# A change to a kernel

A Trainium2 kernel in raw Bass. Each change is traced through the code before it is run; then its result is given, and at the end why.

## The inputs

From the reference program:

~~~python
D_MODEL = 2048
BATCH = 1
SEQ = 256
DEPTH = 1
CHUNK = 64
NORM_EPS = 1e-6
RWKV_HEAD_DIM = 64
RWKV_HEADS = D_MODEL // RWKV_HEAD_DIM
RWKV_DECAY_LORA = 96
RWKV_AAA_LORA = 96
RWKV_GATE_LORA = 256
RWKV_GN_EPS = 64e-5
GDN_HEAD_DIM = 128
GDN_HEADS = D_MODEL // GDN_HEAD_DIM
GDN_CONV = 4
D_FF = -(-8 * D_MODEL // (3 * 256)) * 256
RWKV_SPLITS = (D_MODEL, D_MODEL, D_MODEL, RWKV_DECAY_LORA, RWKV_AAA_LORA, RWKV_GATE_LORA)
RWKV_COLS = sum(RWKV_SPLITS)
IN_SPLITS = (RWKV_COLS, 3 * D_MODEL, D_MODEL, GDN_HEADS, GDN_HEADS, D_MODEL, D_MODEL)
IN_COLS = sum(IN_SPLITS)
kernel_name = 'hybrid_rwkv7_gdn_sandwich_block'
_drawn_inputs = setup_inputs
def setup_inputs(seed: int = 0) -> dict:
    key = jax.random.key(seed)
    ks = jax.random.split(key, 26)
    L, D = DEPTH, D_MODEL
    nrm = lambda kk, shape, s: s * jax.random.normal(kk, shape, jnp.float32)
    gain = lambda kk, shape: 1.0 + nrm(kk, shape, 0.05)
    dt = jnp.exp(jax.random.uniform(ks[21], (L, GDN_HEADS), jnp.float32, math.log(1e-3), math.log(1e-1)))
    return {
        'x': nrm(ks[0], (BATCH, SEQ, D), 1.0),
        'norm_mix_pre': gain(ks[1], (L, D)),
        'norm_mix_post': gain(ks[2], (L, D)),
        'norm_ffn_pre': gain(ks[3], (L, D)),
        'norm_ffn_post': gain(ks[4], (L, D)),
        'w_in': nrm(ks[5], (L, D, IN_COLS), D ** -0.5),
        'rwkv_mix': jax.random.uniform(ks[6], (L, RWKV_COLS), jnp.float32),
        'rwkv_w0': jnp.linspace(-5.0, 1.0, D, dtype=jnp.float32)[None, :] + nrm(ks[7], (L, D), 0.1),
        'rwkv_w2': nrm(ks[8], (L, RWKV_DECAY_LORA, D), 0.1 * RWKV_DECAY_LORA ** -0.5),
        'rwkv_a0': nrm(ks[9], (L, D), 0.1),
        'rwkv_a2': nrm(ks[10], (L, RWKV_AAA_LORA, D), 0.1 * RWKV_AAA_LORA ** -0.5),
        'rwkv_g2': nrm(ks[11], (L, RWKV_GATE_LORA, D), RWKV_GATE_LORA ** -0.5),
        'rwkv_k_k': 0.85 + nrm(ks[12], (L, D), 0.05),
        'rwkv_k_a': gain(ks[13], (L, D)),
        'rwkv_r_k': nrm(ks[14], (L, RWKV_HEADS, RWKV_HEAD_DIM), 0.1),
        'rwkv_ln_w': gain(ks[15], (L, D)),
        'rwkv_ln_b': nrm(ks[16], (L, D), 0.02),
        'gdn_conv_w': nrm(ks[17], (L, GDN_CONV, 3 * D), GDN_CONV ** -0.5),
        'gdn_a_log': jnp.log(jax.random.uniform(ks[18], (L, GDN_HEADS), jnp.float32, 1.0, 16.0)),
        'gdn_dt_bias': dt + jnp.log(-jnp.expm1(-dt)),
        'gdn_norm_w': gain(ks[19], (L, GDN_HEAD_DIM)),
        'w_out': nrm(ks[20], (L, D, D), D ** -0.5),
        'ffn_w_gate': nrm(ks[22], (L, D, D_FF), D ** -0.5),
        'ffn_w_up': nrm(ks[23], (L, D, D_FF), D ** -0.5),
        'ffn_w_down': nrm(ks[24], (L, D_FF, D), D_FF ** -0.5),
    }
def setup_inputs(seed=0):
    import zlib
    import numpy as np
    out = dict(_drawn_inputs(seed))
    spreads = {}
    factors = {'rwkv_w2': 8.0, 'rwkv_k_k': 4.411, 'rwkv_ln_b': 5.102}
    for name, (base, spread) in spreads.items():
        noise = np.random.default_rng([zlib.crc32(name.encode()), seed]).standard_normal(out[name].shape)
        drawn = base * np.exp(spread * noise) if base else spread * noise
        out[name] = jnp.asarray(drawn.astype(out[name].dtype))
    for name, factor in factors.items():
        out[name] = (out[name] * factor).astype(out[name].dtype)
    return out
~~~

## The kernel

This version passes the check below. Parts that the changes do not touch are left out, as marked.

~~~python
from contextlib import ExitStack
import math
import numpy as np
import concourse.bass as bass
from concourse import mybir
F32 = mybir.dt.float32
F32R = mybir.dt.float32r
I32 = mybir.dt.int32
ALU = mybir.AluOpType
ACT = mybir.ActivationFunctionType
AX = mybir.AxisListType
P = 128
D = 2048
T = 256
NT = T // P
KC = D // P
NU = D // P
CH = 64
# ... lines 19 to 29 left out
NORM_EPS = 1e-6
GN_EPS = 64e-5
KAPPA = math.exp(-0.5)
PW = 384
QU = 24
QL = 16
LW = 480
OW = (344, 344, 344, 344, 336, 336)
OAT = (0, 344, 688, 1032, 1376, 1712)
OP = len(OW)
OG = 7
OQ = OG * OP
QALL = QL + QU * NU
QBUF = 4
# ... lines 44 to 47 left out
NORM1, NORM2 = 14, 15
OMM, OKA, HW0, HA0 = 22, 25, 26, 27
NPAR = 28
class Steps:
    def __init__(self, sem, names):
        self.sem, self.names, self.n, self.next = sem, list(names), len(names), 0
        assert len(set(names)) == len(names)
    def at(self, name):
        assert self.names[self.next] == name, (name, self.names[self.next])
        self.next = (self.next + 1) % self.n
        return 1
    def after(self, name, unit=0, lag=0):
        return unit * self.n + (self.names.index(name) + 1 - lag * self.n)
    def step(self, name, ins):
        ins.then_inc(self.sem, self.at(name))
def rsqrt_names(tag):
    return [f"{tag}{i}" for i in range(11)]
def rsqrt(nc, dve, done, tag, unit, y, v, t, lag=0):
    names = iter(rsqrt_names(tag))
    def step(ins):
        name = next(names)
        done.step(name, ins)
        dve.wait_ge(done.sem, done.after(name, unit, lag))
    step(nc.vector.tensor_scalar(y.bitcast(I32), v.bitcast(I32), -0.5, 1597463007.0, ALU.mult, ALU.add))
    step(nc.vector.tensor_scalar(v, v, -0.5, None, ALU.mult))
    for _ in range(3):
        step(nc.vector.tensor_tensor(t, y, y, ALU.mult))
        step(nc.vector.tensor_tensor(t, t, v, ALU.mult))
        step(nc.vector.scalar_tensor_tensor(y, t, 1.5, y, ALU.add, ALU.mult))
def build(nc, a, out):
    with ExitStack() as ctx:
        def sb(name, shape, dt=F32, c=ctx):
            return c.enter_context(nc.sbuf_tensor(name, shape, dt))
        def sem(name):
            return ctx.enter_context(nc.semaphore(name))
        ps = ctx.enter_context(nc.psum_tensor("ps", [P, 8, 512], F32))
        xh = sb("xh", [P, KC, T], F32R)
        xl = sb("xl", [P, KC, T], F32R)
        ident = sb("ident", [P, P])
        par = sb("par", [P, NPAR, NU])
        par2 = par[:].rearrange("p a b -> p (a b)")
        keep = sb("keep", [P, KC, T])
        mixT = keep
        stage = sb("stage", [P, 3 * 8 * PW])
        hi_all = sb("hi_all", [P, QBUF * 2 * PW], F32R)
        lo_all = sb("lo_all", [P, QBUF * 2 * PW], F32R)
        early = sb("early", [P, 3 * D])
# ... lines 95 to 100 stand in the diff
        rows_in = sem("rows_in")
        tiles = sem("tiles")
        x_in = [sem(f"x_in{i}") for i in range(2)]
        masks_made = sem("masks_made")
        hi_ready, lo_ready = sem("hi_ready"), sem("lo_ready")
        quantum_done, pass_out = sem("quantum_done"), sem("pass_out")
# ... lines 107 to 115 left out
        hi, lo = ([x[:, 2 * PW * i:2 * PW * (i + 1)].rearrange("p (k n) -> p k n", k=2) for i in range(QBUF)]
# ... lines 117 to 172 left out
        def product(o, kc, t, high, low):
            xs = slice(t * P, (t + 1) * P)
# ... lines 175 to 177 left out
        def project(pe, u, q):
# ... lines 179 to 181 left out
            pe.wait_ge(lo_ready, count(u, q + 1))
# ... lines 183 to 185 left out
            last.then_inc(quantum_done, 1)
        def project_lora(pe, q):
            pe.wait_ge(lo_ready, count(None, q + 1))
            for t in range(NT):
                last = product(ps[:, 4 + t, 0:LW], q, t, split_of(hi, None, q), split_of(lo, None, q))
            last.then_inc(quantum_done, 1)
        def take_out(act, u, j):
            act.wait_ge(quantum_done, count(u, 8 * (j + 1)))
            for t in range(NT):
                last = nc.scalar.activation(pu[:, t, (j % 3) * PW:(j % 3 + 1) * PW], ps[:, 6 + t, 0:PW], ACT.Copy)
            last.then_inc(pass_out, 1)
# ... lines 197 to 203 stand in the diff
        def out_pass(n):
            return n // OG if n < OQ else n - OQ
        def out_columns(n):
            p = out_pass(n)
            return slice(OAT[p], OAT[p] + OW[p])
# ... lines 209 to 219 left out
        def out_quantum(n):
# ... lines 221 to 225 left out
            at = c.start - (OAT[4] if n >= OQ + 4 else 0)
            return tile[:, :, at:at + c.stop - c.start]
        def load_out_weights(sp):
            for j in range(2 * OP + 2):
                sp.wait_ge(lo_ready, QALL + out_last(j - 3) + 1 if j >= 3 else 24 * (NU - 1) + (4 * (10 + j) - 8))
                to = out_raw(j)
                if j < 2 * OP:
                    k0, cs = 8 * (j % 2), slice(OAT[j // 2], OAT[j // 2] + OW[j // 2])
# ... lines 234 to 256 left out
        def out_pe(pe, n, bank, kc0, first):
            pe.wait_ge(lo_ready, QALL + n + 1)
            w = OW[out_pass(n)]
            for k in range(2):
                kc = kc0 + k
                for t in range(NT):
                    xs, o = slice(t * P, (t + 1) * P), ps[:, bank + t, 0:w]
# ... lines 264 to 281 left out
        def take_part(act, p):
            act.wait_ge(quantum_done, QALL + OG * (p + 1))
            b = part_bank(p)
            nc.scalar.activation(part[:, :, OAT[p]:OAT[p] + OW[p]], ps[:, b:b + NT, 0:OW[p]], ACT.Copy).then_inc(pass_out, 1)
        def mix_hi(act, g):
            act.wait_ge(quantum_done, count(NU - 1, 17 + g))
            nc.scalar.activation(xh[:, 2 * g:2 * g + 2, :], mixT[:, 2 * g:2 * g + 2, :], ACT.Copy).then_inc(mixed_hi, 1)
        def mix_lo(dve, g):
            dve.wait_ge(mixed_hi, g + 1)
            nc.vector.tensor_tensor(xl[:, 2 * g:2 * g + 2, :], mixT[:, 2 * g:2 * g + 2, :],
                                    xh[:, 2 * g:2 * g + 2, :].bitcast(F32), ALU.subtract).then_inc(mixed_lo, 1)
        def out_sum_dve(dve, p):
            dve.wait_ge(quantum_done, QALL + OQ + p + 1)
# ... lines 295 to 300 stand in the diff
                if p + t:
                    act.wait_ge(out_square, NT * p + t)
                nc.scalar.activation(junk_out[:, 0:OW[p]], part[:, t, OAT[p]:OAT[p] + OW[p]], ACT.Square,
                                     accum_out=ssy[:, t, p:p + 1]).then_inc(out_square, 1)
        G8 = range(KC // 2)
        pre_dve = Steps(sem("pre_dve"), ["par", "var0"] + rsqrt_names("rs0_") + ["xs0", "var1"] + rsqrt_names("rs1_") + ["xs1"]
                        + [f"lo{g}" for g in G8]
                        + ["omm", "oka", "hw0", "ha0", "lomm0", "lomm1", "lomm2", "lomm3", "gnw"]
                        + ["shift0", "shift1", "shift2", "shift3", "tlg", "beta", "y", "ymax", "yabs", "sp", "g"])
# ... lines 310 to 341 stand in the diff
        lnw = mb("lnw", [P, P])
        lnb = mb("lnb", [P, P])
        def load_lora(eng, u):
            eng.dma_start(w2s[:], a["rwkv_w2"][0][:, bass.ds(u * P, P)]).then_inc(lora_in, 16)
            eng.dma_start(a2s[:], a["rwkv_a2"][0][:, bass.ds(u * P, P)]).then_inc(lora_in, 16)
        def load_gate(eng, u):
            g2 = a["rwkv_g2"][0].rearrange("(k p) n -> p k n", p=P)
            eng.dma_start(g2s[:], g2[:, :, bass.ds(u * P, P)]).then_inc(gate_in, 16)
        def load_lnw(eng, u):
            eng.dma_start(lnw[:], a["rwkv_ln_w"][0][bass.ds(u * P, P)].partition_broadcast(P)).then_inc(lnw_in, 16)
        def load_lnb(eng, u):
            eng.dma_start(lnb[:], a["rwkv_ln_b"][0][bass.ds(u * P, P)].partition_broadcast(P)).then_inc(lnb_in, 16)
        N_SMALL = 7
        N_ROWS = 14
        with ExitStack() as c1:
            def tb(name, shape, dt=F32):
                return sb(name, shape, dt, c1)
            xt = tb("xt", [P, NT, D])
            junk = tb("junk", [P, D])
            prow = [tb(f"prow{i}", [P, P]) for i in range(3)]
            ss = tb("ss", [P, NT])
# ... lines 363 to 456 left out
                            act.wait_ge(A.sem, A.after("ss0"))
# ... lines 458 to 512 left out
                    def step(name, ins):
                        D_.step(name, ins)
                        dve.wait_ge(D_.sem, D_.after(name))
                    dve.wait_ge(Pe.sem, Pe.after("par"))
                    step("par", nc.vector.tensor_copy(par2[:, 0:352], ps[:, 7, 0:352]))
# ... lines 518 to 561 left out
                    step("sp", nc.vector.scalar_tensor_tensor(sp2[:], sp2[:], 0.0, sp1[:], ALU.max, ALU.add))
# ... lines 563 to 575 left out
                    pe.wait_ge(D_.sem, D_.after("xs1"))
# ... lines 577 to 591 left out
        with ExitStack() as c2:
            def tb(name, shape, dt=F32):
                return sb(name, shape, dt, c2)
# ... lines 595 to 601 left out
            rkv, qkv, sq = rows_of(0, 3), rows_of(3, 3), rows_of(6, 3)
# ... lines 603 to 614 left out
            wlast = tb("wlast", [P, T // CH])
# ... lines 616 to 630 stand in the diff
            yc = tb("yc", [P, 6, BK // 2])
# ... lines 632 to 673 left out
            E, A, V, G = (Steps(m, names) for m, names in zip(front_sem, (pe_names, act_names, dve_names, pool_names)))
# ... lines 675 to 689 left out
                def after(steps, name):
                    wait(pe, steps, name, u, lag)
# ... lines 692 to 758 left out
                def after(steps, name):
                    wait(pe, steps, name, u)
# ... lines 761 to 946 left out
            def mix_act(act, u, prev, more):
# ... lines 948 to 963 left out
                def after(steps, name):
                    wait(act, steps, name, u)
# ... lines 966 to 1062 left out
                for b, even in enumerate(QUADS[0::2]):
                    fn(f"xf{b}", xt_[even, :, QUADS[1]], ps[even, 2, T:T + 6 * BK].rearrange("p (a j) -> p a j", a=6),
                       scale=-1.0)
# ... lines 1066 to 1070 left out
            def finish_act(act, u):
# ... lines 1072 to 1081 left out
                squares_act(act, u, 0)
                fill(OQ + QBUF - n_at[0])
# ... lines 1084 to 1089 stand in the diff
            def ts_v(steps, name, o, x, s1, s2, op0, op1=ALU.bypass):
                if s2 is None:
# ... lines 1092 to 1094 left out
            def stv_v(steps, name, o, x, s, y, op0=ALU.mult, op1=ALU.add):
# ... lines 1096 to 1099 left out
                def after(steps, name):
                    wait(dve, steps, name, u, lag)
# ... lines 1102 to 1123 left out
                def after(steps, name):
                    wait(dve, steps, name, u, lag)
                def done(name):
                    after(VB, name)
# ... lines 1128 to 1184 left out
                def after(steps, name):
                    wait(dve, steps, name, u)
                def done(name):
                    after(V, name)
# ... lines 1189 to 1340 left out
            def finish_dve(dve, u):
# ... lines 1342 to 1353 left out
                fill(OQ + QBUF - n_at[0])
                turn_dve(dve, u, 0)
                fill(1)
                for p in range(OP):
# ... lines 1358 to 1363 stand in the diff
                wait(pool, VB, "r10", u, lag)
                tt_g(GB, "on", oo[:], oo[:], rs[:, 4:6].unsqueeze(2).to_broadcast([P, NT, P]))
                wait(pool, GB, "on", u, lag)
                tt_g(GB, "onw", oo[:], oo[:], gnw[:].unsqueeze(1).to_broadcast([P, NT, P]))
# ... lines 1368 to 1370 left out
                def after(steps, name):
                    wait(pool, steps, name, u)
# ... lines 1373 to 1405 left out
            with nc.Block() as block:
                @block.sync
                def _(sp):
                    for u in range(1, NU):
                        load_unit_weights(sp, u)
                    load_out_weights(sp)
                    wait(sp, V, "xi", NU - 1)
                    wait(sp, E, "g", NU - 1)
# ... lines 1414 to 1419 stand in the diff
                        nc.gpsimd.memset(tile[:], 0.0)
                    mix_pool(pool, 0, False)
                    for u in range(1, NU):
                        mix_pool(pool, u, True)
                    output_pool(pool, NU - 1, 0)
                @block.scalar
                def _(act):
                    mix_act(act, 0, False, True)
                    for u in range(1, NU - 1):
                        mix_act(act, u, True, True)
                    mix_act(act, NU - 1, True, False)
                    finish_act(act, NU - 1)
                @block.vector
                def _(dve):
                    mix_dve(dve, 0, False, True)
                    for u in range(1, NU - 1):
                        mix_dve(dve, u, True, True)
                    mix_dve(dve, NU - 1, True, False)
                    finish_dve(dve, NU - 1)
                @block.tensor
                def _(pe):
                    mix_pe(pe, 0, False, True)
                    for u in range(1, NU - 1):
                        mix_pe(pe, u, True, True)
# ... lines 1444 to 1580 stand in the diff
                load_down(0, 0, QD - 4)
                load_down(1, 1, QD)
# ... lines 1583 to 1673 stand in the diff
                        for t in range(NT):
                            c0 = (k % 2) * T + t * P
# ... lines 1676 to 1681 stand in the diff
                        if q == 0 and not first:
# ... lines 1683 to 1705 stand in the diff
def kernel(**inputs):
# ... lines 1707 to 1718 left out
~~~

## The check

Each version is built for the chip and then run in the instruction-level simulator with its race detector on. The run must end, and the outputs must be finite and agree with the reference within bounds. A version can fail by a data race, a semaphore race, a deadlock, NaN or inf, wrong values, a read of memory that it has not written, or a refusal by the build. The simulator fills memory that was never written with NaN and refuses most reads of bytes that still belong to an earlier tile.

## Change 1, to the kernel above

~~~diff
--- before.py
+++ after.py
@@ -95,6 +95,8 @@
         x1 = early[:, 0:2 * D].rearrange("p (t n) -> p t n", t=NT)
         row = early[:, 2 * D:3 * D]
         ssy = sb("ssy", [P, NT, OP])
+        late = sb("late", [P, 17 * T])
+        scaled = late[:, 0:2 * D].rearrange("p (t n) -> p t n", t=NT)
         part = keep[:].rearrange("p a b -> p (a b)").rearrange("p (t n) -> p t n", t=NT)
         weights_in = [sem(f"weights_in{i}") for i in range(3)]
         small_in = sem("small_in")
@@ -197,7 +199,7 @@
         def pass_columns(u, j):
             return 3 * u + (3 + j)
         mixed_hi, mixed_lo = sem("mixed_hi"), sem("mixed_lo")
-        out_sum, out_square = sem("out_sum"), sem("out_square")
+        out_sum, out_square, out_scaled = sem("out_sum"), sem("out_square"), sem("out_scaled")
         x1_in, row_in = sem("x1_in"), sem("row_in")
         w_out3 = a["w_out"][0].rearrange("(kc p) n -> p kc n", p=P)
         junk_out = mb("junk_out", [P, OW[0]])
@@ -295,6 +297,13 @@
             dve.wait_ge(pass_out, 3 * NU + 2 + p + 1)
             cs, b = slice(OAT[p], OAT[p] + OW[p]), last_bank(p)
             nc.vector.tensor_tensor(part[:, :, cs], part[:, :, cs], ps[:, b:b + NT, 0:OW[p]], ALU.add).then_inc(out_sum, 1)
+        def out_scale_dve(dve, p):
+            if p == 0:
+                dve.wait_ge(row_in, 16)
+            dve.wait_ge(out_sum, p + 1)
+            cs = slice(OAT[p], OAT[p] + OW[p])
+            nc.vector.tensor_tensor(scaled[:, :, cs], part[:, :, cs], row[:, cs].unsqueeze(1).to_broadcast([P, NT, OW[p]]),
+                                    ALU.mult).then_inc(out_scaled, 1)
         def out_square_act(act, p):
             act.wait_ge(out_sum, p + 1)
             for t in range(NT):
@@ -310,32 +319,67 @@
         pre_act = Steps(sem("pre_act"), ["ss0", "ss1"] + [f"hi{g}" for g in G8]
                         + ["un0", "un1", "un2", "un3", "tlw", "tla", "tlg", "beta", "alog", "exp", "ln"])
         pre_pe = Steps(sem("pre_pe"), ["par"] + [f"x{g}" for g in G8] + ["lora"])
-        def transpose_x_pe(pe, done, src, read_out, groups=G8):
+        def transpose_x_pe(pe, done, src, read_out, groups=G8, bank=0):
             for g in groups:
                 if g >= 4:
                     pe.wait_ge(read_out.sem, read_out.after(f"lo{g - 4}"))
                 for k in range(2):
                     for t in range(NT):
-                        last = nc.tensor.transpose(ps[:, g % 4, k * T + t * P:k * T + (t + 1) * P],
+                        last = nc.tensor.transpose(ps[:, bank + g % 4, k * T + t * P:k * T + (t + 1) * P],
                                                    src[:, t, (2 * g + k) * P:(2 * g + k + 1) * P], ident[:])
                 done.step(f"x{g}", last)
-        def transpose_x_act(act, done, turned, weight, groups=G8):
+        def transpose_x_act(act, done, turned, weight, groups=G8, bank=0):
             for g in groups:
                 act.wait_ge(turned.sem, turned.after(f"x{g}"))
                 for k in range(2):
                     kc = 2 * g + k
-                    last = nc.scalar.activation(xh[:, kc, :], ps[:, g % 4, k * T:(k + 1) * T], ACT.Copy,
+                    last = nc.scalar.activation(xh[:, kc, :], ps[:, bank + g % 4, k * T:(k + 1) * T], ACT.Copy,
                                                 scale=par[:, weight, kc:kc + 1])
                 done.step(f"hi{g}", last)
-        def transpose_x_dve(dve, done, high, weight, groups=G8):
+        def transpose_x_dve(dve, done, high, weight, groups=G8, bank=0):
             for g in groups:
                 dve.wait_ge(high.sem, high.after(f"hi{g}"))
                 for k in range(2):
                     kc = 2 * g + k
                     last = nc.vector.scalar_tensor_tensor(
-                        xl[:, kc, :], ps[:, g % 4, k * T:(k + 1) * T], par[:, weight, kc:kc + 1],
+                        xl[:, kc, :], ps[:, bank + g % 4, k * T:(k + 1) * T], par[:, weight, kc:kc + 1],
                         xh[:, kc, :].bitcast(F32), ALU.mult, ALU.subtract)
                 done.step(f"lo{g}", last)
+        CB = 512
+        NB = D // CB
+        wr = stage[:, 0:16 * CB].rearrange("p (s k n) -> p s k n", s=4, k=4)
+        whi, wlo = ([x[:, 2 * CB * i:2 * CB * (i + 1)].rearrange("p (k n) -> p k n", k=2) for i in range(3)]
+                    for x in (hi_all, lo_all))
+        x2 = part
+        ffn_landed = [sem(f"ffn_in{i}") for i in range(4)]
+        ffn_hi, ffn_lo, ffn_used = sem("ffn_hi"), sem("ffn_lo"), sem("ffn_used")
+        wg = a["ffn_w_gate"][0].rearrange("(kc p) n -> p kc n", p=P)
+        wu = a["ffn_w_up"][0].rearrange("(kc p) n -> p kc n", p=P)
+        def ffn_quantum(q):
+            return wr[:, (q // 2) % 4, 2 * (q % 2):2 * (q % 2) + 2, :]
+        def load_ffn(sp, jb, f):
+            kc = 4 * (f % 4)
+            sp.dma_start(wr[:, f % 4, :, :], (wg if f < 4 else wu)[:, kc:kc + 4, bass.ds(jb * CB, CB)]
+                         ).then_inc(ffn_landed[f % 4], 16)
+        def stage_hi(act, n, b, src):
+            if not (isinstance(n, int) and n < 2):
+                act.wait_ge(ffn_used, n - 1)
+            nc.scalar.activation(whi[b], src, ACT.Copy).then_inc(ffn_hi, 1)
+        def stage_lo(dve, n, b, src):
+            dve.wait_ge(ffn_hi, n + 1)
+            nc.vector.tensor_tensor(wlo[b], src, whi[b].bitcast(F32), ALU.subtract).then_inc(ffn_lo, 1)
+        def stage_mm(pe, n, b, left_hi, left_lo, o, first, tokens=range(NT)):
+            pe.wait_ge(ffn_lo, n + 1)
+            for k in range(2):
+                for t in tokens:
+                    xs = slice(t * P, (t + 1) * P)
+                    nc.tensor.matmul(o(t), left_hi[:, k, xs], whi[b][:, k, :], start=first and k == 0, stop=False,
+                                     skip_group_check=True)
+                    nc.tensor.matmul(o(t), left_hi[:, k, xs], wlo[b][:, k, :], start=False, stop=False,
+                                     skip_group_check=True)
+                    last = nc.tensor.matmul(o(t), left_lo[:, k, xs], whi[b][:, k, :], start=False, stop=False,
+                                            skip_group_check=True)
+            return last
         w2s = mb("w2s", [LORA_W, P])
         a2s = mb("a2s", [LORA_A, P])
         g2s = mb("g2s", [P, 2, P])
@@ -616,15 +660,15 @@
             glast = tb("glast", [P, T // CH])
             dd = tb("dd", [P, NT, P])
             sqo = tb("sqo", [P, 2, T])
-            dm = tb("dm", [P, NT, 2, CH])
-            vt = tb("vt", [P, NT, P])
-            vb = tb("vb", [P, NT, P])
-            kd = tb("kd", [P, NT, P])
-            bt = tb("bt", [P, 2, T // CH, CH])
-            tr = tb("tr", [P, 6, 2, CH])
-            sl = tb("sl", [P, T // CH, 2, 2, CH])
-            sv = tb("sv", [P, T // CH, 2, CH])
-            uv = tb("uv", [P, T // CH, 2, CH])
+            def late_rows(at, n):
+                return late[:, at * T:(at + n) * T]
+            dm = late_rows(0, 1).rearrange("p (t a j) -> p t a j", t=NT, a=2)
+            vt, vb, kd = (late_rows(1 + i, 1).rearrange("p (t n) -> p t n", t=NT) for i in range(3))
+            bt = late_rows(4, 2).rearrange("p (h c j) -> p h c j", h=2, c=T // CH)
+            tr = late_rows(6, 3).rearrange("p (c a j) -> p c a j", c=6, a=2)
+            sl = late_rows(9, 4).rearrange("p (c h a j) -> p c h a j", c=T // CH, h=2, a=2)
+            sv = late_rows(13, 2).rearrange("p (c h j) -> p c h j", c=T // CH, h=2)
+            uv = late_rows(15, 2).rearrange("p (c h j) -> p c h j", c=T // CH, h=2)
             xi = tb("xi", [P, 6, BK])
             xs = tb("xs", [P, 6, BK])
             xt_ = tb("xit", [P, 6, CH])
@@ -1084,6 +1128,10 @@
                 turn_act(act, u, 0)
                 fill(OQ + OP - n_at[0])
                 for p in range(OP):
+                    if p == OP - 1:
+                        act.wait_ge(ffn_landed[0], 16)
+                        act.wait_ge(quantum_done, QALL + OQ + 4)
+                        stage_hi(act, 0, 0, ffn_quantum(0))
                     out_square_act(act, p)
             def tt_v(steps, name, o, x, y, op=ALU.mult):
                 steps.step(name, nc.vector.tensor_tensor(o, x, y, op))
@@ -1358,6 +1406,8 @@
                     out_sum_dve(dve, p)
                     if p == 0:
                         fill(1)
+                    out_scale_dve(dve, p)
+                stage_lo(dve, 0, 0, ffn_quantum(0))
             def tt_g(steps, name, o, x, y, op=ALU.mult):
                 steps.step(name, nc.gpsimd.tensor_tensor(o, x, y, op))
             def output_pool(pool, u, lag):
@@ -1414,6 +1464,9 @@
                     wait(sp, A, "kd1", NU - 1)
                     sp.dma_start(x1, a["x"][0].rearrange("(t p) n -> p t n", p=P)).then_inc(x1_in, 16)
                     sp.dma_start(row, a["norm_mix_post"][0].partition_broadcast(P)).then_inc(row_in, 16)
+                    for f, split in enumerate((OQ, OQ + 4, OQ + 4, OQ + OP)):
+                        sp.wait_ge(lo_ready, QALL + split)
+                        load_ffn(sp, 0, f)
                 @block.gpsimd
                 def _(pool):
                     for tile in clear:
@@ -1444,137 +1497,51 @@
                     mix_pe(pe, NU - 1, True, False)
                     finish_pe(pe, NU - 1)
         mix_ctx.close()
-        CB = 512
-        NB = D // CB
-        wr = stage[:, 0:16 * CB].rearrange("p (s k n) -> p s k n", s=4, k=4)
-        whi, wlo = ([x[:, 2 * CB * i:2 * CB * (i + 1)].rearrange("p (k n) -> p k n", k=2) for i in range(2)]
-                    for x in (hi_all, lo_all))
         ssx = sb("ssx", [P, NT])
         rr = sb("rr", [P, NT])
         rtm = sb("rtm", [P, NT])
-        x2 = part
-        class Stream:
-            def __init__(self, tag):
-                self.landed = [sem(f"{tag}_in{i}") for i in range(4)]
-                self.hi, self.lo, self.used = sem(f"{tag}_hi"), sem(f"{tag}_lo"), sem(f"{tag}_used")
-        def stage_hi(act, s, n, src):
-            if not (isinstance(n, int) and n < 2):
-                act.wait_ge(s.used, n - 1)
-            nc.scalar.activation(whi[s.par], src, ACT.Copy).then_inc(s.hi, 1)
-            s.par ^= 1
-        def stage_lo(dve, s, n, src):
-            dve.wait_ge(s.hi, n + 1)
-            nc.vector.tensor_tensor(wlo[s.par], src, whi[s.par].bitcast(F32), ALU.subtract).then_inc(s.lo, 1)
-            s.par ^= 1
-        def stage_mm(pe, s, n, left_hi, left_lo, o, first, last):
-            pe.wait_ge(s.lo, n + 1)
-            for k in range(2):
-                for t in range(NT):
-                    xs = slice(t * P, (t + 1) * P)
-                    nc.tensor.matmul(o(t), left_hi[:, k, xs], whi[s.par][:, k, :], start=first and k == 0, stop=False,
-                                     skip_group_check=True)
-                    nc.tensor.matmul(o(t), left_hi[:, k, xs], wlo[s.par][:, k, :], start=False, stop=False,
-                                     skip_group_check=True)
-                    mm = nc.tensor.matmul(o(t), left_lo[:, k, xs], whi[s.par][:, k, :], start=False,
-                                          stop=last and k == 1, skip_group_check=True)
-            mm.then_inc(s.used, 1)
-            s.par ^= 1
-        post_act = [f"sq{i}" for i in range(2 * NB)]
-        post_dve = ["sum", "var"] + rsqrt_names("p") + ["n0", "n1", "a0", "a1"]
-        def post_norm_dve(dve, V, sums, src, y, base, dst):
-            def done(name):
-                dve.wait_ge(V.sem, V.after(name))
-            V.step("sum", nc.vector.tensor_reduce(ssx[:], sums, AX.X, ALU.add))
-            done("sum")
-            V.step("var", nc.vector.tensor_scalar(ssx[:], ssx[:], 1.0 / D, NORM_EPS, ALU.mult, ALU.add))
-            done("var")
-            rsqrt(nc, dve, V, "p", 0, rr[:], ssx[:], rtm[:])
-            for t in range(NT):
-                V.step(f"n{t}", nc.vector.scalar_tensor_tensor(
-                    y[:, t, :].rearrange("p (n c) -> p n c", c=CB), src(t), rr[:, t:t + 1],
-                    row.rearrange("p (n c) -> p n c", c=CB), ALU.mult, ALU.mult))
-            for t in range(NT):
-                done(f"n{t}")
-                V.step(f"a{t}", nc.vector.tensor_tensor(dst[:, t, :], y[:, t, :], base[:, t, :], ALU.add))
-        with ExitStack() as c3:
-            y1 = sb("y1", [P, NT, D], F32, c3)
-            junk = sb("junk3", [P, D], F32, c3)
-            A = Steps(sem("out_act"), ["ss0", "ss1", "xs0", "xs1"] + [f"hi{g}" for g in G8])
-            V = Steps(sem("out_dve"), post_dve + ["v2"] + rsqrt_names("q") + [f"lo{g}" for g in G8])
-            E = Steps(sem("out_pe"), [f"x{g}" for g in G8])
-            with nc.Block() as block:
-                @block.scalar
-                def _(act):
-                    for t in range(NT):
-                        act.wait_ge(V.sem, V.after(f"a{t}"))
-                        if t:
-                            act.wait_ge(A.sem, A.after("ss0"))
-                        A.step(f"ss{t}", nc.scalar.activation(junk[:], x2[:, t, :], ACT.Square,
-                                                              accum_out=ssx[:, t:t + 1]))
-                    act.wait_ge(V.sem, V.after("q10"))
-                    for t in range(NT):
-                        A.step(f"xs{t}", nc.scalar.activation(y1[:, t, :], x2[:, t, :], ACT.Copy,
-                                                              scale=rr[:, t:t + 1]))
-                    transpose_x_act(act, A, E, NORM2)
-                @block.vector
-                def _(dve):
-                    dve.wait_ge(x1_in, 16)
-                    dve.wait_ge(row_in, 16)
-                    post_norm_dve(dve, V, ssy[:], lambda t: part[:, t, :].rearrange("p (n c) -> p n c", c=CB),
-                                  y1[:], x1, x2)
-                    dve.wait_ge(A.sem, A.after("ss1"))
-                    V.step("v2", nc.vector.tensor_scalar(ssx[:], ssx[:], 1.0 / D, NORM_EPS, ALU.mult, ALU.add))
-                    dve.wait_ge(V.sem, V.after("v2"))
-                    rsqrt(nc, dve, V, "q", 0, rr[:], ssx[:], rtm[:])
-                    transpose_x_dve(dve, V, A, NORM2)
-                @block.tensor
-                def _(pe):
-                    pe.wait_ge(A.sem, A.after("xs1"))
-                    transpose_x_pe(pe, E, y1, V)
+        half_rs = sb("half_rs", [P, NT])
+        gate_rs = sb("gate_rs", [P, NT])
         hidT = sb("hidT", [P, FKC, T])
         hh = [sb(f"hh{i}", [P, 2, T], F32R) for i in range(2)]
         hl = [sb(f"hl{i}", [P, 2, T], F32R) for i in range(2)]
-        tg_ = sb("ffn_tanh", [P, NT, CB])
-        gg = sb("ffn_gate", [P, NT, CB])
-        hid = sb("ffn_hidden", [P, NT, CB])
+        tg_, gg, hid = (late[:, NT * CB * i:NT * CB * (i + 1)].rearrange("p (t n) -> p t n", t=NT) for i in range(3))
+        whi.append(xh[:, 0:4, :].rearrange("p (k a) n -> p k (a n)", k=2))
+        wlo.append(xl[:, 0:4, :].rearrange("p (k a) n -> p k (a n)", k=2))
         y2 = x1
-        sq4 = sb("sq4", [P, NT, NB])
-        S = Stream("ffn")
+        sink = hidT[:, 0:2, :].rearrange("p a c -> p (a c)")
         row2_in, result_out = sem("row2_in"), sem("result_out")
         tanh_done, gate_done, hidden_done = sem("tanh_done"), sem("gate_done"), sem("hidden_done")
         turned, stored = sem("turned"), sem("stored")
         down_in = [sem(f"down_in{i}") for i in range(2)]
         left_hi, left_lo = sem("left_hi"), sem("left_lo")
-        A = Steps(sem("ffn_act"), post_act)
-        V = Steps(sem("ffn_dve"), post_dve)
-        wg = a["ffn_w_gate"][0].rearrange("(kc p) n -> p kc n", p=P)
-        wu = a["ffn_w_up"][0].rearrange("(kc p) n -> p kc n", p=P)
+        down_sum, down_square = sem("down_sum"), sem("down_square")
+        A = Steps(sem("ffn_act"), [f"hi{g}" for g in G8] + ["ss0", "ss1"])
+        V = Steps(sem("ffn_dve"), ["sum", "var"] + rsqrt_names("p") + ["x0", "x1"]
+                  + [n for g in G8 for n in ([f"lo{g}", f"x{g + 2}"] if g < 6 else [f"lo{g}"])]
+                  + ["v2"] + rsqrt_names("q") + ["half", "gate"]
+                  + [n for t in range(NT) for n in [f"w{t}{b}" for b in (3, 2, 0, 1)] + [f"sum{t}", f"var{t}"] + rsqrt_names(f"r{t}_") + [f"y{t}0", f"y{t}1"]])
+        E = Steps(sem("ffn_pe"), [f"x{g}" for g in G8])
         wd = a["ffn_w_down"][0].rearrange("(j k p) n -> j p k n", k=2, p=P)
         QF = 2 * (KC // 2)
         QD = QF * FB
         JD = FKC // 2
-        def quantum(q):
-            return wr[:, (q // 2) % 4, 2 * (q % 2):2 * (q % 2) + 2, :]
+        QE = QD + NB * (JD - 1)
         def down_quantum(s, b):
             return wr[:, 2 * s:2 * s + 2, :, :].rearrange("p k a c -> p k (a c)")[:, :, b * CB:(b + 1) * CB]
         with nc.Block() as block:
             @block.sync
             def _(sp):
-                def load(jb, f, first):
-                    if not (first and f < 4):
-                        sp.wait_ge(S.lo, jb * QF + 2 * f - 6)
-                    w = wg if f < 4 else wu
-                    kc = 4 * (f % 4)
-                    sp.dma_start(wr[:, f % 4, :, :], w[:, kc:kc + 4, bass.ds(jb * CB, CB)]
-                                 ).then_inc(S.landed[f % 4], 16)
-                for f in range(8):
-                    load(0, f, True)
+                for f in range(4, 8):
+                    sp.wait_ge(ffn_lo, 2 * f - 6)
+                    load_ffn(sp, 0, f)
                 sp.dma_start(row, a["norm_ffn_post"][0].partition_broadcast(P)).then_inc(row2_in, 16)
                 with sp.Fori(1, FB) as jb:
                     for f in range(8):
-                        load(jb, f, False)
+                        sp.wait_ge(ffn_lo, jb * QF + 2 * f - 6)
+                        load_ffn(sp, jb, f)
                 def load_down(j, s, split):
-                    sp.wait_ge(S.lo, split)
+                    sp.wait_ge(ffn_lo, split)
                     src = wd[j] if isinstance(j, int) else wd[bass.ds(j, 1)].rearrange("o p k n -> p (o k) n")
                     sp.dma_start(wr[:, 2 * s:2 * s + 2, :, :].rearrange("p k a c -> p k (a c)"), src
                                  ).then_inc(down_in[s], 16)
@@ -1583,91 +1550,183 @@
                 with sp.Fori(1, JD // 2) as jj:
                     for s in range(2):
                         load_down(jj * 2 + s, s, jj * (2 * NB) + (QD + (s + 1) * NB - 2 * NB))
-                sp.wait_ge(V.sem, V.after("a1"))
-                sp.dma_start(out[0].rearrange("(t p) n -> p t n", p=P), y2).then_inc(result_out, 16)
-                sp.wait_ge(result_out, 16)
+                for t in range(NT):
+                    for h in range(2):
+                        sp.wait_ge(V.sem, V.after(f"y{t}{h}"))
+                        cs = slice(h * D // 2, (h + 1) * D // 2)
+                        sp.dma_start(out[0][t * P:(t + 1) * P, cs], y2[:, t, cs]).then_inc(result_out, 16)
+                sp.wait_ge(result_out, 64)
             @block.scalar
             def _(act):
-                S.par = 0
                 def store(jb):
                     act.wait_ge(turned, jb + 1)
                     nc.scalar.activation(hidT[:, bass.ds(jb * 4, 4), :],
                                          ps[:, 4:6, :].rearrange("p a (k c) -> p (a k) c", c=T), ACT.Copy
                                          ).then_inc(stored, 1)
+                def high(g):
+                    transpose_x_act(act, A, E, NORM2, range(g, g + 1), 4)
                 def block_act(jb, first):
                     for q in range(QF):
-                        if q % 2 == 0:
-                            act.wait_ge(S.landed[(q // 2) % 4], jb * 32 + 16 * (q // 8 + 1))
-                        stage_hi(act, S, jb * QF + q, quantum(q))
+                        if not (first and q == 0):
+                            if q % 2 == 0:
+                                act.wait_ge(ffn_landed[(q // 2) % 4], jb * 32 + 16 * (q // 8 + 1))
+                            stage_hi(act, jb * QF + q, q % 2, ffn_quantum(q))
+                        if first and q == 1:
+                            high(0)
+                            high(1)
+                        if first and 1 <= q <= 6:
+                            high(q + 1)
+                        if first and q == 8:
+                            for t in range(NT):
+                                act.wait_ge(V.sem, V.after("x7"))
+                                if t:
+                                    act.wait_ge(A.sem, A.after("ss0"))
+                                A.step(f"ss{t}", nc.scalar.activation(scaled[:, 0, :], x2[:, t, :], ACT.Square,
+                                                                      accum_out=ssx[:, t:t + 1]))
                         if q == 3 and not first:
                             store(jb - 1)
                         if q == 9:
-                            act.wait_ge(S.used, jb * QF + QF // 2)
-                            nc.scalar.activation(tg_[:], ps[:, 0:2, :], ACT.Tanh, scale=0.5).then_inc(tanh_done, 1)
+                            act.wait_ge(ffn_used, jb * QF + QF // 2)
+                            if first:
+                                act.wait_ge(V.sem, V.after("half"))
+                            for t in range(NT):
+                                last = nc.scalar.activation(tg_[:, t, :], ps[:, t, :], ACT.Tanh, scale=half_rs[:, t:t + 1])
+                            last.then_inc(tanh_done, 1)
                 block_act(0, True)
                 with act.Fori(1, FB) as jb:
                     block_act(jb, False)
                 store(FB - 1)
                 def down_act(j, s, n, landed):
-                    if not isinstance(j, int):
-                        act.wait_ge(S.used, n - NB)
+                    if not isinstance(j, int) or j >= 2:
+                        act.wait_ge(ffn_used, n - NB)
                     nc.scalar.activation(hh[s][:], hidT[:, bass.ds(j * 2, 2), :], ACT.Copy).then_inc(left_hi, 1)
                     act.wait_ge(down_in[s], landed)
                     for b in range(NB):
-                        stage_hi(act, S, n + b, down_quantum(s, b))
+                        stage_hi(act, n + b, b % 2, down_quantum(s, b))
                 act.wait_ge(stored, FB)
                 for s in range(2):
                     down_act(s, s, QD + NB * s, 16)
-                with act.Fori(1, JD // 2) as jj:
+                with act.Fori(1, JD // 2 - 1) as jj:
                     for s in range(2):
                         down_act(jj * 2 + s, s, jj * (2 * NB) + (QD + NB * s), jj * 16 + 16)
-                act.wait_ge(S.used, QD + NB * JD)
+                down_act(JD - 2, 0, QE - NB, 8 * JD)
+                act.wait_ge(ffn_used, QE - NB)
+                nc.scalar.activation(hh[1][:], hidT[:, 2 * JD - 2:2 * JD, :], ACT.Copy).then_inc(left_hi, 1)
+                act.wait_ge(down_in[1], 8 * JD)
+                for b in (2, 3, 0, 1):
+                    if b < 2:
+                        act.wait_ge(ffn_used, QE - 1 + b)
+                    nc.scalar.activation(whi[b], down_quantum(1, b), ACT.Copy).then_inc(ffn_hi, 1)
                 for t in range(NT):
+                    act.wait_ge(down_sum, t + 1)
                     for b in range(NB):
                         if t + b:
-                            act.wait_ge(A.sem, A.after(f"sq{t * NB + b - 1}"))
-                        A.step(f"sq{t * NB + b}", nc.scalar.activation(tg_[:, 0, :], ps[:, 2 * b + t, :], ACT.Square,
-                                                                       accum_out=sq4[:, t, b:b + 1]))
+                            act.wait_ge(down_square, NB * t + b)
+                        if b >= 2:
+                            act.wait_ge(V.sem, V.after(f"w{t}{b}"))
+                        nc.scalar.activation(sink, ps[:, 2 * b + t, :], ACT.Square, accum_out=ssy[:, t, b:b + 1]
+                                             ).then_inc(down_square, 1)
             @block.vector
             def _(dve):
-                S.par = 0
+                def done(name):
+                    dve.wait_ge(V.sem, V.after(name))
+                def new_x(g):
+                    cs = slice(2 * P * g, 2 * P * (g + 1))
+                    for t in range(NT):
+                        last = nc.vector.scalar_tensor_tensor(x2[:, t, cs], scaled[:, t, cs], rr[:, t:t + 1], x1[:, t, cs],
+                                                              ALU.mult, ALU.add)
+                    V.step(f"x{g}", last)
+                def low(g):
+                    transpose_x_dve(dve, V, A, NORM2, range(g, g + 1), 4)
                 def hidden(jb):
-                    dve.wait_ge(S.used, jb * QF + QF)
-                    nc.vector.scalar_tensor_tensor(hid[:], gg[:], 0.5, ps[:, 2:4, :], ALU.mult, ALU.mult
-                                                   ).then_inc(hidden_done, 1)
+                    dve.wait_ge(ffn_used, jb * QF + QF)
+                    for t in range(NT):
+                        last = nc.vector.scalar_tensor_tensor(hid[:, t, :], gg[:, t, :], gate_rs[:, t:t + 1], ps[:, 2 + t, :],
+                                                              ALU.mult, ALU.mult)
+                    last.then_inc(hidden_done, 1)
+                def second_norm():
+                    dve.wait_ge(A.sem, A.after("ss1"))
+                    V.step("v2", nc.vector.tensor_scalar(ssx[:], ssx[:], 1.0 / D, NORM_EPS, ALU.mult, ALU.add))
+                    done("v2")
+                    rsqrt(nc, dve, V, "q", 0, rr[:], ssx[:], rtm[:])
+                    V.step("half", nc.vector.tensor_scalar(half_rs[:], rr[:], 0.5, None, ALU.mult))
+                    done("half")
+                    V.step("gate", nc.vector.tensor_tensor(gate_rs[:], half_rs[:], rr[:], ALU.mult))
+                    done("gate")
                 def block_dve(jb, first):
                     for q in range(QF):
-                        stage_lo(dve, S, jb * QF + q, quantum(q))
+                        if not (first and q == 0):
+                            stage_lo(dve, jb * QF + q, q % 2, ffn_quantum(q))
+                        if first and q == 1:
+                            low(1)
+                            new_x(3)
+                        if first and 2 <= q <= 7:
+                            low(q)
+                            if q < 6:
+                                new_x(q + 2)
+                        if first and q == 8:
+                            second_norm()
                         if q == 1 and not first:
                             dve.wait_ge(gate_done, jb)
                             hidden(jb - 1)
                         if q == 9:
                             dve.wait_ge(tanh_done, jb + 1)
-                            nc.vector.scalar_tensor_tensor(gg[:], tg_[:], 1.0, ps[:, 0:2, :], ALU.add, ALU.mult
+                            nc.vector.scalar_tensor_tensor(gg, tg_, 1.0, ps[:, 0:2, :], ALU.add, ALU.mult
                                                            ).then_inc(gate_done, 1)
+                V.step("sum", nc.vector.tensor_reduce(ssx[:], ssy[:], AX.X, ALU.add))
+                done("sum")
+                V.step("var", nc.vector.tensor_scalar(ssx[:], ssx[:], 1.0 / D, NORM_EPS, ALU.mult, ALU.add))
+                done("var")
+                rsqrt(nc, dve, V, "p", 0, rr[:], ssx[:], rtm[:])
+                dve.wait_ge(x1_in, 16)
+                new_x(0)
+                new_x(1)
+                low(0)
+                new_x(2)
                 block_dve(0, True)
                 with dve.Fori(1, FB) as jb:
                     block_dve(jb, False)
                 dve.wait_ge(gate_done, FB)
                 hidden(FB - 1)
-                def down_dve(j, s, n):
+                def left(j, s):
                     dve.wait_ge(left_hi, j + 1)
                     nc.vector.tensor_tensor(hl[s][:], hidT[:, bass.ds(j * 2, 2), :], hh[s][:].bitcast(F32),
                                             ALU.subtract).then_inc(left_lo, 1)
+                def down_dve(j, s, n):
+                    left(j, s)
                     for b in range(NB):
-                        stage_lo(dve, S, n + b, down_quantum(s, b))
+                        stage_lo(dve, n + b, b % 2, down_quantum(s, b))
                 for s in range(2):
                     down_dve(s, s, QD + NB * s)
-                with dve.Fori(1, JD // 2) as jj:
+                with dve.Fori(1, JD // 2 - 1) as jj:
                     for s in range(2):
                         down_dve(jj * 2 + s, s, jj * (2 * NB) + (QD + NB * s))
+                down_dve(JD - 2, 0, QE - NB)
+                left(JD - 1, 1)
+                for i, b in enumerate((2, 3, 0, 1)):
+                    stage_lo(dve, QE + i, b, down_quantum(1, b))
                 dve.wait_ge(row2_in, 16)
-                dve.wait_ge(A.sem, A.after(f"sq{2 * NB - 1}"))
-                post_norm_dve(dve, V, sq4[:], lambda t: ps[:].rearrange("p (n t) c -> p n t c", t=NT)[:, :, t, :],
-                              y2, x2, y2)
+                for t in range(NT):
+                    one = slice(t, t + 1)
+                    dve.wait_ge(down_sum, t + 1)
+                    for b in (3, 2, 0, 1):
+                        if b < 2:
+                            dve.wait_ge(down_square, NB * t + b + 1)
+                        cs = slice(CB * b, CB * b + CB)
+                        V.step(f"w{t}{b}", nc.vector.tensor_tensor(y2[:, t, cs], ps[:, 2 * b + t, :], row[:, cs], ALU.mult))
+                    dve.wait_ge(down_square, NB * t + NB)
+                    V.step(f"sum{t}", nc.vector.tensor_reduce(ssx[:, one], ssy[:, t, 0:NB], AX.X, ALU.add))
+                    done(f"sum{t}")
+                    V.step(f"var{t}", nc.vector.tensor_scalar(ssx[:, one], ssx[:, one], 1.0 / D, NORM_EPS, ALU.mult, ALU.add))
+                    done(f"var{t}")
+                    rsqrt(nc, dve, V, f"r{t}_", 0, rr[:, one], ssx[:, one], rtm[:, one])
+                    done(f"w{t}1")
+                    for h in range(2):
+                        cs = slice(h * D // 2, (h + 1) * D // 2)
+                        V.step(f"y{t}{h}", nc.vector.scalar_tensor_tensor(y2[:, t, cs], y2[:, t, cs], rr[:, one], x2[:, t, cs],
+                                                                         ALU.mult, ALU.add))
             @block.tensor
             def _(pe):
-                S.par = 0
                 def turn(jb):
                     pe.wait_ge(hidden_done, jb + 1)
                     for k in range(4):
@@ -1676,6 +1735,9 @@
                             last = nc.tensor.transpose(ps[:, 4 + k // 2, c0:c0 + P], hid[:, t, k * P:(k + 1) * P],
                                                        ident[:])
                     last.then_inc(turned, 1)
+                def turn_x(g):
+                    pe.wait_ge(V.sem, V.after(f"x{g}"))
+                    transpose_x_pe(pe, E, x2, V, range(g, g + 1), 4)
                 def block_pe(jb, first):
                     for q in range(QF):
                         g = q // (QF // 2)
@@ -1683,23 +1745,34 @@
                             pe.wait_ge(gate_done, jb)
                         if q == 2 and not first:
                             turn(jb - 1)
+                        if first and q < 8:
+                            for x in (range(3) if q == 0 else range(q + 2, min(q + 3, 8))):
+                                turn_x(x)
+                            pe.wait_ge(V.sem, V.after(f"lo{q}"))
                         kc = 2 * (q % (QF // 2))
-                        stage_mm(pe, S, jb * QF + q, xh[:, kc:kc + 2, :], xl[:, kc:kc + 2, :],
-                                 lambda t: ps[:, 2 * g + t, :], kc == 0, kc == KC - 2)
+                        stage_mm(pe, jb * QF + q, q % 2, xh[:, kc:kc + 2, :], xl[:, kc:kc + 2, :],
+                                 lambda t: ps[:, 2 * g + t, :], kc == 0).then_inc(ffn_used, 1)
                 block_pe(0, True)
                 with pe.Fori(1, FB) as jb:
                     block_pe(jb, False)
                 turn(FB - 1)
                 pe.wait_ge(stored, FB)
-                def down_pe(j, s, n, first, last):
+                def down_pe(j, s, n, first):
                     pe.wait_ge(left_lo, j + 1)
                     for b in range(NB):
-                        stage_mm(pe, S, n + b, hh[s][:], hl[s][:], lambda t: ps[:, 2 * b + t, :], first, last)
+                        stage_mm(pe, n + b, b % 2, hh[s][:], hl[s][:], lambda t: ps[:, 2 * b + t, :], first
+                                 ).then_inc(ffn_used, 1)
                 for s in range(2):
-                    down_pe(s, s, QD + NB * s, s == 0, False)
-                with pe.Fori(1, JD // 2) as jj:
+                    down_pe(s, s, QD + NB * s, s == 0)
+                with pe.Fori(1, JD // 2 - 1) as jj:
                     for s in range(2):
-                        down_pe(jj * 2 + s, s, jj * (2 * NB) + (QD + NB * s), False, False)
+                        down_pe(jj * 2 + s, s, jj * (2 * NB) + (QD + NB * s), False)
+                down_pe(JD - 2, 0, QE - NB, False)
+                pe.wait_ge(left_lo, JD)
+                for t in range(NT):
+                    for i, b in enumerate((2, 3, 0, 1)):
+                        last = stage_mm(pe, QE + i, b, hh[1][:], hl[1][:], lambda t_: ps[:, 2 * b + t_, :], False, (t,))
+                    last.then_inc(down_sum, 1)
 _INS = ["x", "norm_mix_pre", "norm_mix_post", "norm_ffn_pre", "norm_ffn_post", "w_in", "rwkv_mix", "rwkv_w0",
         "rwkv_w2", "rwkv_a0", "rwkv_a2", "rwkv_g2", "rwkv_k_k", "rwkv_k_a", "rwkv_r_k", "rwkv_ln_w", "rwkv_ln_b",
         "gdn_conv_w", "gdn_a_log", "gdn_dt_bias", "gdn_norm_w", "w_out", "ffn_w_gate", "ffn_w_up", "ffn_w_down"]
~~~

### Trace

1. Hunks in order.
 - `late` is [P, 17*T], with the view `scaled`.
 - `out_scaled` semaphore and `out_scale_dve`.
 - `bank=` argument on the x transposes; FFN helpers move up; `whi`/`wlo` get 3 buffers; `ffn_*` semaphores.
 - `dm`..`uv` become views of `late`.
 - ACT and DVE stage FFN quantum 0 inside the mix block; SP loads f=0..3 there.
 - The separate norm block goes. Its work enters FFN block 0 on banks 4-7.
 - The second RMS factor moves into `half_rs` and `gate_rs`.
 - The last down step is token-major on buffers 2, 3, 0, 1; the post-norm is per token; output goes in four DMAs.

2. Views of `late`. Rows 1+3+2+3+4+2+2 = 17, and each shape matches (`sl` is 4*2*2*64 = 1024 = 4 rows). `scaled` takes columns 0..4095 of 4352. Nothing overlaps among the mix views.

3. SBUF in the FFN phase, bytes per partition.
 - xh, xl, keep 49152; ident 512; par 1792; stage 36864; hi_all and lo_all 24576; early 24576; ssy 48; late 17408. Sum 154928.
 - hidT is 44*256*4 = 45056, hh and hl 8192, five small tensors 40. Total 208216.
 - The Trainium skill gives about 208 KiB usable, so about 4,600 remain over the printed tensors. The mix phase only moves `late` between contexts. The first phase grows by 17 KiB and its total cannot be formed from the printed lines.

4. Does `out_scale_dve` overwrite `late` while unit 15 still reads it? p=0 follows `dve.wait_ge(quantum_done, QALL + OQ + p + 1)` in `out_sum_dve`. That quantum is the first of those after OQ, which take the last kc pair, so unit 15's mixed output, and with it the recurrence, precedes it. PE completes in order, which covers matmul readers. Left-out lines hold the other readers; the data chain passes through them. `row` has `row_in` 16, and `part` has `out_sum`.

5. Early FFN loads. wr slots are stage columns 0-2047, 2048-4095, 4096-6143, 6144-8191; raw slots are 3072 wide. The splits OQ, OQ+4, OQ+4, OQ+6 fit j=11, 12, 13 in raw slots 0, 1, 2. `out_raw` is left out, so that placement cannot be confirmed. lo_ready does imply both hi and lo reads are done.
 Can SP block? DVE reaches QALL+OQ+6 through `fill(1)` at p=0, before `out_scale_dve(0)` waits for `row_in`, and SP issues row before any of these loads. ACT's `ffn_landed[0]` needs only split OQ. There is no cycle.

6. Quantum 0 writes hi_all columns 0..1023, which are old buffers 0 and part of 1 (768 each). QALL = 400, so quanta 42..47 use buffers 2, 3, 0, 1, 2, 3 if the rotation is modulo QBUF. The wait `quantum_done, QALL + OQ + 4` covers 42..45, the last users of 0 and 1. `stage_lo` waits `ffn_hi` 1 and follows `out_sum_dve(5)`. Both buffers are free by then.

7. Removed norm block: its waits were x1_in, row_in, V, A and E steps. x1_in is now before `new_x(0)`, row_in in `out_scale_dve`. ssy was already read without a semaphore across the block boundary, so that boundary is the order used for part, ssy and scaled.

8. Pipeline of block 0. DVE step order is x0, x1, lo0, x2, lo1, x3, .. lo5, x7, lo6, lo7, equal to the V list. ACT gives hi0, hi1, hi2 at q=1, up to hi7 at q=6. PE turns 0, 1, 2 at q=0, 3 at q=1, 7 at q=5.
 - First trip: DVE low(0) needs hi0, ACT needs E x0, PE needs V x0, already issued. high(2) needs x2, which follows lo0 and only hi0.
 - Middle, q=3: ACT stage_hi(3) needs ffn_used 2, so lo1; high(4) needs x4, issued by DVE at q=2 after hi2 from ACT's q=1. No cycle.
 - Last: low(7) needs hi7 from ACT q=6, which needs x7 from DVE q=5.

9. Bank conflicts there: matmuls fill banks 0-1 while transposes use 4-7. Group 4 reuses bank 4 after `lo0`, itself after hi0. ACT and DVE never read one bank together, since `low` waits for `hi`. PE waits lo7 before q=7, so the later `turn` into banks 4-5 is clear.

10. `late` in the FFN. ACT uses scaled[:, 0, :] as square scratch only after V x7, the last scaled read. tg_ (columns 0..1023) is written after `half`, which follows ss1. gg (1024..2047) follows tanh_done. hid (2048..3071) overlays token 1 of scaled, last read by DVE in x7, which DVE's own waits in `second_norm` cover before hid is written.

11. Algebra. G and U are built from unnormalized x2 times NORM2. tanh(G*rr/2), gg = (tanh+1)G, and hid = gg*(rr²/2)*U equals silu(rr G)*(rr U). rr's old value is last used by x7, before rsqrt "q" rewrites it. ssx is rewritten by ACT after x7, when "p" is finished. The values hold.

12. Loads and the down loop. The wait 2f-6 for f=4 is 2, releasing slot 0's quanta 0 and 1; `load_down(0, 0, QD-4)` follows quanta 8..11. JD = 22; loops cover j = 2..19, then 20 and 21; landed 8*22 = 176 = 11 loads. hh[0] for j=20 waits QE-2NB, after j=18. hh[1] for j=21 waits QE-NB, after j=19.

13. Last quanta. whi[2] is untouched earlier in this block; whi[3] is xh 0:4, dead after QD. b=0 waits QE-1 (quantum QE-2, buffer 0 done), b=1 waits QE. wlo follows through ffn_hi. PE needs ffn_lo QE+i+1 and raises down_sum 1, then 2. Nothing waits for a ffn_used above QE.

14. Tail banks. ACT squares 0, 1, 2, 3; DVE reads 3, 2, 0, 1. ACT waits w{t}2 and w{t}3, DVE waits down_square 4t+1 and 4t+2, so no bank is shared at once. PE's t=1 banks are the odd ones while t=0 is read from even ones. sink lies in hidT 0:2, last read for j=0. `sum{t}` waits 4t+4, `y` follows w{t}1 and rsqrt. Each tensor_tensor has one PSUM input. Four output DMAs give 64.

15. All matmuls of `stage_mm` now have stop=False. The Trainium skill says last_mm has no observable effect and a synchronised mid-group read is allowed; `skip_group_check=True` stays.

16. No fault follows from the printed lines. The riskiest new access is the early DMA into stage, held by `sp.wait_ge(lo_ready, QALL + split)`, whose slot map is partly hidden; next is `scaled` over the recurrence buffers, closed by `quantum_done, QALL + OQ + p + 1`. The forecast is a pass.

Verdict before the run: it passes the check (chance of passing: 80 in 100).

### Result

The version passed the check. It also gave the right result on a Trainium2 chip.

## Why change 1 passed

A near version failed with a data race:

~~~text
PsumBankConflict: PSUM bank conflict (core 0): Activation READ(ps) and the earlier DVE READ(ps) both use PSUM bank 0, partitions 0-31, and nothing orders them: the earlier instruction is DVE instruction #2831 and engine Activation is only synchronized with DVE instructions through #2830.
Prior Instruction I-23107 : DVE TensorTensor wait:S[down_sum]>=1 out=[dt.float32@early_set:[[6144, 128], [1, 2048]]] in=[dt.float32@ps_set:[[4096, 128], [1024, 4], [1, 512]], dt.float32@early_set+4096:[[6144, 128], [1, 2048]]] op=AluOpType.mult  update:S[ffn_dve]++1
[cut]
~~~

From that version to this one (the hunks that bear on the fault; 2 others are left out):

~~~diff
--- before.py
+++ after.py
@@ -1530,6 +1530,4 @@
         def down_quantum(s, b):
             return wr[:, 2 * s:2 * s + 2, :, :].rearrange("p k a c -> p k (a c)")[:, :, b * CB:(b + 1) * CB]
-        def tokens(t):
-            return ps[:].rearrange("p (n t) c -> p n t c", t=NT)[:, :, t, :]
         with nc.Block() as block:
             @block.sync
@@ -1622,7 +1620,11 @@
                 for t in range(NT):
                     act.wait_ge(down_sum, t + 1)
-                    if t:
-                        act.wait_ge(down_square, t)
-                    nc.scalar.activation(sink, tokens(t), ACT.Square, accum_out=ssx[:, t:t + 1]).then_inc(down_square, 1)
+                    for b in range(NB):
+                        if t + b:
+                            act.wait_ge(down_square, NB * t + b)
+                        if b >= 2:
+                            act.wait_ge(V.sem, V.after(f"w{t}{b}"))
+                        nc.scalar.activation(sink, ps[:, 2 * b + t, :], ACT.Square, accum_out=ssy[:, t, b:b + 1]
+                                             ).then_inc(down_square, 1)
             @block.vector
             def _(dve):
@@ -1705,17 +1707,19 @@
                     stage_lo(dve, QE + i, b, down_quantum(1, b))
                 dve.wait_ge(row2_in, 16)
-                def weighted(t):
-                    dve.wait_ge(down_sum, t + 1)
-                    V.step(f"w{t}", nc.vector.tensor_tensor(
-                        y2[:, t, :].rearrange("p (n c) -> p n c", c=CB), tokens(t),
-                        row.rearrange("p (n c) -> p n c", c=CB), ALU.mult))
                 for t in range(NT):
                     one = slice(t, t + 1)
-                    weighted(t)
-                    dve.wait_ge(down_square, t + 1)
+                    dve.wait_ge(down_sum, t + 1)
+                    for b in (3, 2, 0, 1):
+                        if b < 2:
+                            dve.wait_ge(down_square, NB * t + b + 1)
+                        cs = slice(CB * b, CB * b + CB)
+                        V.step(f"w{t}{b}", nc.vector.tensor_tensor(y2[:, t, cs], ps[:, 2 * b + t, :], row[:, cs], ALU.mult))
+                    dve.wait_ge(down_square, NB * t + NB)
+                    V.step(f"sum{t}", nc.vector.tensor_reduce(ssx[:, one], ssy[:, t, 0:NB], AX.X, ALU.add))
+                    done(f"sum{t}")
                     V.step(f"var{t}", nc.vector.tensor_scalar(ssx[:, one], ssx[:, one], 1.0 / D, NORM_EPS, ALU.mult, ALU.add))
                     done(f"var{t}")
                     rsqrt(nc, dve, V, f"r{t}_", 0, rr[:, one], ssx[:, one], rtm[:, one])
-                    done(f"w{t}")
+                    done(f"w{t}1")
                     for h in range(2):
                         cs = slice(h * D // 2, (h + 1) * D // 2)
~~~

The place most easily broken is the token tail, where ACT squares and DVE weights the same PSUM banks: for t=0 banks 0, 2, 4, 6, for t=1 banks 1, 3, 5, 7. Both engines start from the same `down_sum` value. The passing code starts them at opposite ends. ACT takes b = 0, 1, 2, 3, with `act.wait_ge(V.sem, V.after(f"w{t}{b}"))` for b >= 2. DVE takes 3, 2, 0, 1, with `dve.wait_ge(down_square, NB * t + b + 1)` for b < 2. Each bank thus has one reader finished before the other begins, and the waits form no cycle.

The near version read `tokens(t)`, all four banks, in one instruction on each engine. The message names the DVE TensorTensor that waits `S[down_sum]>=1` and reads `[1024, 4], [1, 512]` of `ps`, against an Activation read of bank 0. ACT was synchronized only through DVE #2830, and the conflicting instruction is #2831. Its `down_square` wait came after that read.

The deciding rule is on the skill page and in the message: two engines must not use one bank and quadrant unordered, reads against reads included. The page measured ScalarE-read with VectorE-read colliding on trn2. The near version on a chip: not run.

The trace in hindsight. Step 14 decided it: it paired each ACT wait with the opposite DVE wait bank by bank and also kept PE's odd-bank t=1 writes apart from the even banks read for t=0. Recounted: 208216 bytes and about 4,600 left, QALL 400, buffers 2, 3, 0, 1, 2, 3 for quanta 42 to 47, landed 176.

Steps 4, 5 and 6 leaned on left-out lines: the other readers of `late`, `out_raw`, and the buffer rotation. The pass raises no complaint about these or about first-phase space, which step 3 could not total.

To carry over. When two engines read the same PSUM results, check bank by bank that a semaphore orders one read before the other, even though neither writes; a shared wait on the producer gives no such order.
